# Transformer stack with block-sparse, memory attention, recurrent mixing and product-key experts

A Trainium2 kernel in raw Bass, and a series of changes to it. Each change is traced through the code, then its result is given.

Weights stream from HBM in 88 half-chunks through a four-slot ring; ScalarE copies each half into `whi`, GpSimd writes the remainder into `wlo`, and the PE multiplies both against activations that are also split, into `hThi` and `hTlo`. Each chunk's sums, `cmp` apart, collect in one of two pairs of PSUM banks, alternating by chunk, and ScalarE or VectorE takes them out. Between projections the PE transposes normalised rows, VectorE takes them out of PSUM, and the attention, compression, gating and top-16 stages run on the arena's regions. A final loop over 128 expert slices streams their weights through three slots. Counting semaphores such as `hi_ready`, `lo_ready`, `proj_done` and `takenA` order the engines.

## The inputs

The reference program's inputs, by name, type and shape:

~~~text
x: float32 [1, 256, 1024]
p: float32 [2, 1, 256, 256]
norm_gain: float32 [2, 1024]
moba_w_in: float32 [1, 1024, 4096]
moba_q_gain: float32 [1, 64]
moba_k_gain: float32 [1, 64]
moba_w_out: float32 [1, 1024, 1024]
nsa_w_in: float32 [1, 1024, 3632]
nsa_q_gain: float32 [1, 64]
nsa_k_gain: float32 [1, 3, 64]
nsa_cmp_pe: float32 [1, 2, 32, 64]
nsa_cmp_w1: float32 [1, 2, 2048, 256]
nsa_cmp_w2: float32 [1, 2, 256, 64]
nsa_w_out: float32 [1, 1024, 1024]
ple_w_proj: float32 [2, 256, 1024]
ple_gate_gain: float32 [2, 1024]
ple_w_gate: float32 [2, 1024, 1024]
mem_2: float32 [1, 256, 1024]
norm_mix_2: float32 [1, 1024]
w_in_2: float32 [1, 1024, 2560]
conv_w_2: float32 [1, 4, 512]
conv_b_2: float32 [1, 512]
gate_a_w_2: float32 [1, 8, 64, 64]
gate_a_b_2: float32 [1, 512]
gate_x_w_2: float32 [1, 8, 64, 64]
gate_x_b_2: float32 [1, 512]
lru_lambda_2: float32 [1, 512]
rel_bias_2: float32 [1, 8, 257]
norm_grp_a_2: float32 [1, 512]
norm_grp_b_2: float32 [1, 512]
w_out_2: float32 [1, 1024, 1024]
norm_cross_2: float32 [1, 1024]
norm_mem_2: float32 [1, 1024]
w_q_mem_2: float32 [1, 1024, 1024]
w_kv_mem_2: float32 [1, 1024, 2048]
w_o_mem_2: float32 [1, 1024, 1024]
norm_ffn_2: float32 [1, 1024]
w_query_2: float32 [1, 1024, 2048]
sub_keys_2: float32 [1, 8, 2, 128, 128]
expert_u_2: float32 [1, 16384, 1024]
expert_v_2: float32 [1, 16384, 1024]
norm_final_2: float32 [1024]
~~~

## The kernel

This version passes the check below. Parts that the changes do not touch are left out, as marked.

~~~python
import numpy as np
import concourse.bass as bass
from concourse import mybir
from contextlib import ExitStack
FP32 = mybir.dt.float32
F32R = mybir.dt.float32r
U32 = mybir.dt.uint32
ALU = mybir.AluOpType
ACT = mybir.ActivationFunctionType
AX = mybir.AxisListType
P = 128
T = 256
TT = T // P
D = 1024
KT = D // P
CW = 512
HEADS, HD = 16, 64
GROUPS = 4
EPS = 1e-6
NEG = -1e30
UC = CW // 2
UNIT = KT * UC
RING = 4
NCMP, CMP_LEN, CMP_STRIDE = 15, 32, 16
N_KEYS = 128
TOPK = 16
PH = 8
XRING = 3
XBODY = 6
SCALE = HD ** -0.5
MEM_HEADS, MEM_HD = 4, 256
STREAM = (["moba_in"] * 8 + ["moba_out"] * 2 + ["ple0"] * 2 + ["nsa_in"] * 7 + ["cmp"] * 2 + ["nsa_out"] * 2
          + ["ple1"] * 2 + ["mix_in"] * 5 + ["mix_out"] * 2 + ["mem_k"] * 2 + ["mem_v"] * 2 + ["mem_q"] * 2
          + ["mem_o"] * 2 + ["query"] * 4)
NCHUNK = len(STREAM)
def first_of(name):
    return STREAM.index(name)
TAKER = ["V" if s in ("moba_out", "nsa_out", "mix_out", "mem_o") else "-" if s == "cmp" else "A" for s in STREAM]
def taken_before(c, who):
    return 2 * sum(1 for s in TAKER[:max(c, 0)] if s == who)
def columns(**widths):
    at, out = 0, {}
    for name, w in widths.items():
        out[name] = (at, at + w)
        at += w
    return out, at
KEEP, NKEEP = columns(ident=128, iota=128, iota16=16)
TAB, NTAB = columns(cos=2 * 64, sin=2 * 64, cmp_cos=64, cmp_sin=64, causal=256, zeros=256,
                    cmp_mask=2 * 4 * 128, chunk_mask=256, half=2)
NORMS = ["norm0", "ple_gain0", "norm1", "ple_gain1", "mix", "grp", "mem", "cross", "ffn"]
SML, NSML = columns(**{n: 8 for n in NORMS}, moba_q=64, moba_k=64, nsa_q=64, nsa_k1=64, nsa_k2=64, nsa_k0=64,
                    conv_w=16, conv_b=4, gate_a_b=4, gate_x_b=4, lam=4, pe=32, pT=2 * 2 * 256)
FRT, NFRT = columns(bias=8 * 256, wp=2 * 2048, w2=256, glw=8 * 48, bd=2 * 4 * 128)
def build(nc, x_d, mem_d, keep_d, tab_d, sml_d, frt_d, final_d, w_d, sk_d, ex_d, out_d):
    ctx = ExitStack()
    with ctx:
        def sb(name, shape, dt=FP32):
            return ctx.enter_context(nc.sbuf_tensor(name, shape, dt))
        def sem(name):
            return ctx.enter_context(nc.semaphore(name))
# ... lines 61 to 78 left out
        R = arena[:, base:base + 8192]
        rows = R.rearrange("p (t n) -> p t n", t=TT)
        QT = arena[:, base + 8192:base + 10240].rearrange("p (b t) -> p b t", t=T)
        KTb = arena[:, base + 10240:base + 12288].rearrange("p (b t) -> p b t", t=T)
        OR = arena[:, base + 12288:base + 14336].rearrange("p (t n) -> p t n", t=TT)
        S = arena[:, base + 14336:base + 16384]
# ... lines 85 to 92 left out
        def tb(name, r=TAB, t=tab):
            return t[:, r[name][0]:r[name][1]]
        def sm(name):
            return tb(name, SML, sml)
        def fr(name):
            return frt[:, FRT[name][0]:FRT[name][1]]
# ... lines 99 to 115 left out
        gl = sc8[:, 96:192].rearrange("p (t n) -> p t n", t=TT)
        sp = gact[:, 1, 128:152].rearrange("p (a b) -> p a b", b=4)
        cosg = gact[:, 0, 0:64]
        sing = gact[:, 0, 64:128]
        bank = [ctx.enter_context(nc.psum_tensor(f"bank{i}", [P, 512], FP32)) for i in range(8)]
        w_loaded = [sem(f"w_loaded{i}") for i in range(RING)]
        x_loaded, tab_loaded, frt_loaded, mem_loaded = sem("x_loaded"), sem("tab_loaded"), sem("frt_loaded"), sem("mem_loaded")
        sk_loaded, final_loaded = sem("sk_loaded"), sem("final_loaded")
        hi_ready, lo_ready = sem("hi_ready"), sem("lo_ready")
        hThi_ready, hTlo_ready = sem("hThi_ready"), sem("hTlo_ready")
        ftlo_ready = sem("ftlo_ready")
        uhi_ready, ulo_ready, vhi_ready, vlo_ready, ghi_ready, glo_ready = (
            sem(n) for n in ("uhi_ready", "ulo_ready", "vhi_ready", "vlo_ready", "ghi_ready", "glo_ready"))
        hotA, hotG, hotB, x_kept = sem("hotA"), sem("hotG"), sem("hotB"), sem("x_kept")
        ex_loaded = [sem(f"ex_loaded{i}") for i in range(XRING)]
        proj_done, takenA, takenV = sem("proj_done"), sem("takenA"), sem("takenV")
        rows_ready, tr_done, tr_taken = sem("rows_ready"), sem("tr_done"), sem("tr_taken")
        ss_ready, var_ready, root_ready = sem("ss_ready"), sem("var_ready"), sem("root_ready")
        scale_ready = sem("scale_ready")
        s_done, m_ready, p_ready, pt_done, pt_ready, o_done, o_taken = (
            sem(n) for n in ("s_done", "m_ready", "p_ready", "pt_done", "pt_ready", "o_done", "o_taken"))
        ple_done, ple_taken = sem("ple_done"), sem("ple_taken")
        z_ready, gl_done, gl_exp = sem("z_ready"), sem("gl_done"), sem("gl_exp")
        ft_ready, hid_gelu, hidT_done, hidT_ready, cmp_done = (
            sem(n) for n in ("ft_ready", "hid_gelu", "hidT_done", "hidT_ready", "cmp_done"))
        kv_rows_ready, cmp_ready = sem("kv_rows_ready"), sem("cmp_ready")
        dup_done, dup_taken, ropes_done = sem("dup_done"), sem("dup_taken"), sem("ropes_done")
        lam_a, lam_v, xc_ready, ri_done, ri_exp, u_ready, t_ready, y_ready = (
            sem(n) for n in ("lam_a", "lam_v", "xc_ready", "ri_done", "ri_exp", "u_ready", "t_ready", "y_ready"))
        bias_ready, mem_used = sem("bias_ready"), sem("mem_used")
        sc_done, top_ready, g_exp = sem("sc_done"), sem("top_ready"), sem("g_exp")
        hot_ready, hot_used, wt_done, wt_taken = sem("hot_ready"), sem("hot_used"), sem("wt_done"), sem("wt_taken")
        a_done, a_gelu, g_ready, v_done = sem("a_done"), sem("a_gelu"), sem("g_ready"), sem("v_done")
        out_ready, out_stored = sem("out_ready"), sem("out_stored")
        vchain, achain = sem("vchain"), sem("achain")
        block = ctx.enter_context(nc.Block())
        odd_moba = [rows[:, b // 4, 256 * (b % 4):256 * (b % 4) + T] for b in range(8)]
        odd_nsa = [rows[:, b // 2, 1024 + 256 * (b % 2):1024 + 256 * (b % 2) + T] for b in range(4)]
        odd_nsa.append(rows[:, 0, 1536:1536 + T])
        odd_mix = [QT[:, 4 + b, :] for b in range(4)]
        def keys(parity, b, odd, nk):
            return (odd[b] if parity else KTb[:, b, :])[:, 0:nk]
        def group(jobs, out, gates=None):
            return dict(jobs=jobs, out=out, gates=gates)
# ... lines 160 to 216 left out
        def sum_of(j):
            at = 4 * (j["number"] % 3) + j["slot"]
            return sums[:, at:at + 1]
# ... lines 220 to 241 left out
        ACROSS = {c for c in range(NCHUNK) if STREAM[c] in ("mem_k", "mem_q", "query")
# ... lines 243 to 250 left out
        QP = R[:, 0:4096].rearrange("p (b t) -> p b t", b=16)
        SCR = R[:, 4096:8192].rearrange("p (t b n) -> p t b n", t=TT, b=16)
# ... lines 253 to 258 left out
        TS = S[:, 768:896].rearrange("p (h n) -> p h n", h=PH)
        POS = S[:, 896:1024].bitcast(U32).rearrange("p (h n) -> p h n", h=PH)
# ... lines 261 to 264 left out
        SEL = S[:, 1536:1920].rearrange("p (s n) -> p s n", s=3)
        E = S[:, 1920:2048].rearrange("p (h n) -> p h n", h=PH)
        FT = [b.rearrange("p t n -> p (t n)").rearrange("p (a m) -> p a m", a=16) for b in (OR, KTb)]
# ... lines 268 to 279 left out
        def tr_moba_k():
            for g, (t, h) in zip(tr_rows(rows[:, :, 1024:2048], KTb, None), ((t, h) for t in range(TT) for h in range(2))):
                odd = rows[:, h, 0:1024].rearrange("p (b q) -> p b q", b=4)[:, :, P * t:P * t + P]
                yield dict(g, odd=odd)
        def tr_nsa_q():
            for t in range(TT):
                for a in range(2):
                    yield dict(blocks=[rows[:, t, P * (4 * a + r):P * (4 * a + r) + P] for r in range(4)],
                               out=QT[:, 4 * a:4 * a + 4, P * t:P * t + P], gain=None, rows=1)
# ... lines 289 to 293 left out
        def tr_cmp_k():
            yield dict(blocks=[cmp_rows[:, 128:256]], out=KTb[:, 4:5, 0:P], gain=None, rows=1,
                       odd=odd_nsa[4][:, 0:P].unsqueeze(1))
        def tr_y():
            for t in range(TT):
                yield dict(blocks=[la[:, b, P * t:P * t + P] for b in range(4)],
                           out=OR[:, t, 0:512].rearrange("p (b n) -> p b n", b=4), gain=None, rows=1)
        def tr_sel(t):
            yield dict(blocks=[SEL[:, s, :] for s in range(3)], out=idxT[:, :, P * t:P * t + P], gain=None, rows=1)
        def parts_before(name):
            return sum(len(g) for n, g, _ in TR[:NAMES.index(name)] if n in SPLIT)
        def parts_all(name):
            return parts_before(name) + len(TR[NAMES.index(name)][1])
        SPLIT = dict(norm0="moba_in", moba_o="moba_out", ple0="ple0", norm1="nsa_in", nsa_o="nsa_out", ple1="ple1",
                     mix="mix_in", grp="mix_out", mem="mem_k", cross="mem_q", mem_o="mem_o", ffn="query")
        TR = [("norm0", list(tr_rows(x, hT, "norm0")), 2),
# ... lines 310 to 328 left out
        NAMES = [n for n, _, _ in TR]
        def tr_base(name):
            i = NAMES.index(name)
            return sum(len(g) for _, g, _ in TR[:i]), sum(r for _, _, r in TR[:i])
        def tr_all(name):
            return tr_base(name)[0] + len(TR[NAMES.index(name)][1])
        final = arena[:, 0:D]
        @block.sync
        def _(sp_):
            sp_.dma_start(x, x_d).then_inc(x_loaded, 16)
            sp_.dma_start(keep[:, :], keep_d).then_inc(tab_loaded, 16)
            sp_.dma_start(sml, sml_d).then_inc(tab_loaded, 16)
            def load(u):
                if u >= RING:
                    sp_.wait_ge(lo_ready, u - RING + 1)
                sp_.dma_start(slots[u % RING], w_d[u]).then_inc(w_loaded[u % RING], 16)
            for u in range(RING):
                load(u)
            sp_.dma_start(tab, tab_d).then_inc(frt_loaded, 16)
            sp_.dma_start(frt, frt_d).then_inc(frt_loaded, 16)
            for u in range(RING, 2 * NCHUNK):
                if u == 2 * first_of("mem_k"):
                    sp_.wait_ge(tr_done, tr_all("grp"))
                    sp_.wait_ge(y_ready, 1)
                    sp_.dma_start(OR, mem_d).then_inc(mem_loaded, 16)
                if u == 2 * first_of("query"):
                    sp_.wait_ge(o_done, FIRST_JOB[3] + len(PHASES[3]))
                    sp_.dma_start(subk.rearrange("p b n -> p (b n)"), sk_d).then_inc(sk_loaded, 16)
                load(u)
            sp_.wait_ge(wt_done, T // 4)
            for i in range(XRING):
                sp_.dma_start(xslots[i], ex_d[i]).then_inc(ex_loaded[i], 16)
            ex_rounds = ex_d[2:].rearrange("(g j) p n -> j g p n", j=XBODY)
            for i in range(XRING, 2 + XBODY):
                sp_.wait_ge(vlo_ready, i - XRING + 1)
                sp_.dma_start(xslots[i % XRING], ex_d[i]).then_inc(ex_loaded[i % XRING], 16)
            with sp_.Fori(1, (N_KEYS - 2) // XBODY) as g:
                for j in range(XBODY):
                    sp_.wait_ge(vlo_ready, g * XBODY + (2 + j - XRING + 1))
                    sp_.dma_start(xslots[(2 + j) % XRING], ex_rounds[j, bass.ds(g, 1)].rearrange("o p n -> (o p) n"))\
                       .then_inc(ex_loaded[(2 + j) % XRING], 16)
            sp_.wait_ge(a_done, N_KEYS)
            sp_.wait_ge(g_ready, N_KEYS)
            sp_.dma_start(final, final_d).then_inc(final_loaded, 16)
            sp_.wait_ge(out_ready, 1)
            sp_.dma_start(out_d, x).then_inc(out_stored, 16)
            sp_.wait_ge(out_stored, 16)
        def expert_loop(engine, iteration, with_round=False):
            for i in range(2 + XBODY):
                iteration(i, lambda s_, n, by=XBODY: engine.wait_ge(s_, n) if n > 0 else None)
            with engine.Fori(1, (N_KEYS - 2) // XBODY) as g:
                for i in range(2, 2 + XBODY):
                    iteration(i, lambda s_, n, by=XBODY: engine.wait_ge(s_, g * by + n), *((g,) if with_round else ()))
        @block.tensor
        def _(pe):
            mm = nc.tensor.matmul
            def transposes(name):
                groups, signals = tr_base(name)
                for i, g in enumerate(TR[NAMES.index(name)][1]):
# ... lines 388 to 393 left out
                    last.then_inc(tr_done, 1)
            def products(out, hi_pairs, lo_pairs, lo_wait):
                for k, (lhs, rhs) in enumerate(hi_pairs):
                    mm(out, lhs, rhs, start=(k == 0), stop=False)
                lo_wait()
                for k, (lhs, rhs) in enumerate(lo_pairs):
                    last = mm(out, lhs, rhs, start=False, stop=(k == len(lo_pairs) - 1))
                return last
            def project(c):
                if c >= 2:
                    if taken_before(c - 1, "A"):
                        pe.wait_ge(takenA, taken_before(c - 1, "A"))
                    if taken_before(c - 1, "V"):
                        pe.wait_ge(takenV, taken_before(c - 1, "V"))
                for half in range(2):
                    u = 2 * c + half
                    pe.wait_ge(hi_ready, u + 1)
                    wh, wl = (w[:, half, :].rearrange("p (k n) -> p k n", k=KT) for w in (whi, wlo))
                    for j in range(2):
                        if c in ACROSS:
                            out = bank[2 * (c % 2) + half][:, T * j:T * j + T]
                            hi = [(wh[:, k, P * j:P * j + P], h[:, k, :]) for k in range(KT) for h in (hThi, hTlo)]
                            lo = [(wl[:, k, P * j:P * j + P], hThi[:, k, :]) for k in range(KT)]
                        else:
                            out = bank[2 * (c % 2) + j][:, UC * half:UC * half + UC]
                            hi = [(h[:, k, P * j:P * j + P], wh[:, k, :]) for k in range(KT) for h in (hThi, hTlo)]
                            lo = [(hThi[:, k, P * j:P * j + P], wl[:, k, :]) for k in range(KT)]
                        last = products(out, hi, lo, lambda: pe.wait_ge(lo_ready, u + 1))
                    last.then_inc(proj_done, 1)
            def project_all(name):
                for c in range(first_of(name), first_of(name) + STREAM.count(name)):
                    project(c)
            def activations(name):
                pe.wait_ge(hThi_ready, parts_all(name))
                pe.wait_ge(hTlo_ready, parts_all(name))
            def ple(layer):
                if layer == 0:
                    pe.wait_ge(frt_loaded, 32)
                for half in range(2):
                    project(first_of(f"ple{layer}") + half)
                    for t in range(TT):
                        n = 4 * layer + 2 * half + t
                        if n >= 2:
                            pe.wait_ge(ple_taken, n - 1)
                        for k in range(2):
                            last = mm(bank[6 + t][:, :], pT[:, layer, k, P * t:P * t + P],
                                      wp[:, layer, k, CW * half:CW * half + CW], start=(k == 0), stop=(k == 1))
                        last.then_inc(ple_done, 1)
# ... lines 442 to 494 left out
            for i in range(7):
                project(c + i)
                if 1 <= i < 5:
                    pe.wait_ge(kv_rows_ready, 2)
                    pe.wait_ge(gl_exp, 1)
                    for n in (2 * i - 2, 2 * i - 1):
                        if n >= 2:
                            pe.wait_ge(dup_taken, 2 * (n - 1))
                        for t in range(TT):
                            last = nc.tensor.transpose(bank[6 + n % 2][:, P * t:P * t + P],
                                                       twice[:, t, P * n:P * n + P], ident)
                        last.then_inc(dup_done, 1)
            pe.wait_ge(dup_taken, 2 * 2 * GROUPS)
            for v in range(2):
                pe.wait_ge(ft_ready, v + 1)
                for half in range(2):
                    u = 2 * (first_of("cmp") + v) + half
                    pe.wait_ge(hi_ready, u + 1)
                    pe.wait_ge(lo_ready, u + 1)
                    wh, wl = (w[:, half, :].rearrange("p (a n) -> p a n", a=8) for w in (whi, wlo))
                    for i, (f, w) in enumerate(((FThi, wh), (FThi, wl), (FTlo, wh))):
                        if i == 2:
                            pe.wait_ge(ftlo_ready, v + 1)
                        for a in range(8):
                            last = mm(bank[6 + v][:, 0:256], f[:, 8 * half + a, :], w[:, a, :],
                                      start=(half == 0 and a == 0 and i == 0), stop=(half == 1 and a == 7 and i == 2))
                    last.then_inc(proj_done, 1)
                transposes(("nsa_q", "nsa_k")[v])
            for v in range(2):
                pe.wait_ge(hid_gelu, v + 1)
                for b in range(2):
                    last = nc.tensor.transpose(bank[6 + v][:, 256 + P * b:256 + P * b + P], hid[v][:, P * b:P * b + P], ident)
# ... lines 527 to 558 left out
            pe.wait_ge(takenA, taken_before(first_of("mix_out"), "A"))
            pe.wait_ge(bias_ready, 1)
            attention(2)
            transposes("grp")
# ... lines 563 to 579 left out
            for q in range(5):
                if q < 4:
                    project(first_of("query") + q)
                if q > 0:
                    pe.wait_ge(takenA, taken_before(first_of("query") + q, "A"))
                    for t in range(TT):
                        n = 2 * (q - 1) + t
                        if n >= 2:
                            pe.wait_ge(wt_taken, n - 1)
                        for b in range(4 * q - 4, 4 * q):
                            last = mm(bank[6 + n % 2][:, P * (b % 4):P * (b % 4) + P], QP[:, b, P * t:P * t + P],
# ... lines 591 to 599 left out
            with pe.Fori(0, T // 16) as g:
                for r in range(4):
                    pe.wait_ge(hotA, g * 4 + (r + 1))
                    pe.wait_ge(hotG, g * 4 + (r + 1))
                    pe.wait_ge(hotB, g * 4 + (r + 1))
                    pe.wait_ge(wt_taken, g * 4 + (r + 7))
                    for j in range(4):
                        last = mm(bank[6 + r % 2][:, P * j:P * j + P], onehot[:, r, 0, j, :], onehot[:, r, 1, j, :],
                                  start=True, stop=True)
                    last.then_inc(wt_done, 1)
            def act_tile(j):
                h, l = (w[:, j % 2, 0:D].rearrange("p (k n) -> p k n", k=KT) for w in (whi, wlo))
                return (bank[4 + j % 2][:, 0:T],
                        [(h[:, k, :], t[:, k, :]) for k in range(KT) for t in (hThi, hTlo)],
                        [(l[:, k, :], hThi[:, k, :]) for k in range(KT)])
            def out_tile(j, final):
                for t in range(TT):
                    for h in range(2):
# ... lines 618 to 623 left out
            def iteration(i, ge):
                ge(uhi_ready, i + 1)
                ge(a_gelu, i - 1)
                products(*act_tile(i), lambda: ge(ulo_ready, i + 1)).then_inc(a_done, 1)
                if i > 0:
                    ge(vlo_ready, i)
                    ge(glo_ready, i)
                    out_tile(i - 1, False)
            pe.wait_ge(wt_taken, T // 4 + 8)
            expert_loop(pe, iteration)
            pe.wait_ge(vlo_ready, N_KEYS)
            pe.wait_ge(glo_ready, N_KEYS)
            out_tile(N_KEYS - 1, True)
        @block.gpsimd
        def _(pool):
            G = nc.gpsimd
            before = {2 * first_of(chunk) + 2: stage for stage, chunk in SPLIT.items()}
            for u in range(2 * NCHUNK):
                if u in before:
                    n0 = parts_before(before[u])
                    for i, g in enumerate(TR[NAMES.index(before[u])][1]):
                        pool.wait_ge(hThi_ready, n0 + i + 1)
                        G.tensor_tensor(hTlo[g["at"]], hT[g["at"]], hThi[g["at"]], ALU.subtract).then_inc(hTlo_ready, 1)
                for v in range(2):
                    if u == 2 * (first_of("cmp") + v) + 2:
                        pool.wait_ge(ft_ready, v + 1)
                        G.tensor_tensor(FTlo, FT[v], FThi, ALU.subtract).then_inc(ftlo_ready, 1)
                pool.wait_ge(hi_ready, u + 1)
                G.tensor_tensor(wlo[:, u % 2, :], slots[u % RING], whi[:, u % 2, :], ALU.subtract).then_inc(lo_ready, 1)
            def gate_rows(r, gate):
                G.tensor_tensor(onehot[:, r, 0, 0:3], onehot[:, r, 0, 0:3], gate.unsqueeze(2).to_broadcast([P, 3, P]),
                                ALU.mult).then_inc(hotA, 1)
            gates = idxT[:, 2, :].rearrange("p (g r j) -> p r g j", r=4, j=4)
            pool.wait_ge(tr_taken, tr_all("sel1"))
            for r in range(4):
                pool.wait_ge(hot_ready, r + 1)
                gate_rows(r, gates[:, r, 0, 0:3])
            with pool.Fori(1, T // 16) as g:
                for r in range(4):
                    pool.wait_ge(hot_ready, g * 4 + (r + 1))
                    gate_rows(r, gates[:, r, bass.ds(g, 1), 0:3].rearrange("p g j -> p (g j)"))
        @block.scalar
        def _(act):
            A = nc.scalar.activation
            count = [0, 0, 0]
            def step(ins):
                count[0] += 1
                ins.then_inc(achain, 1)
                act.wait_ge(achain, count[0])
            def roots(n):
                count[1] += 1
                act.wait_ge(var_ready, count[1])
                A(root[:, 0:n], var[:, 0:n], ACT.Sqrt).then_inc(root_ready, 1)
            def squares(src, width, parts=1, scratch=S):
                for t in range(TT):
                    for q in range(parts):
                        last = A(scratch[:, 0:width], src[:, t, width * q:width * q + width], ACT.Square,
                                 accum_out=ss[:, parts * t + q:parts * t + q + 1])
                        if not (t == TT - 1 and q == parts - 1):
                            step(last)
                last.then_inc(ss_ready, 1)
            def split():
                u = count[2]
                if u == 2 * NCHUNK:
                    return
                count[2] += 1
                act.wait_ge(w_loaded[u % RING], 16 * (u // RING + 1))
                if u >= 2:
                    act.wait_ge(proj_done, u - 1)
                A(whi[:, u % 2, :], slots[u % RING], ACT.Copy).then_inc(hi_ready, 1)
            def split_on(c):
                split()
                split()
            def take(c, func=ACT.Copy, scale=1.0):
                if c not in ACROSS:
                    split_on(c)
                for j, dst in enumerate(destinations(c)):
                    if c in ACROSS:
                        split()
                    act.wait_ge(proj_done, 2 * c + (j + 1 if c in ACROSS else 2))
                    src = bank[2 * (c % 2) + j][:, :]
                    if c in ACROSS:
                        src = src.rearrange("p (b t) -> p b t", b=2)
                    if c == first_of("mix_in") + 3:
                        A(dst, src, func, scale=half_of[:, 0:1])
                        A(QT[:, 4 + 2 * j:6 + 2 * j, :], src, func, scale=half_of[:, 1:2]).then_inc(takenA, 1)
                    else:
                        A(dst, src, func, scale=scale if isinstance(scale, float) else scale[:, j:j + 1]).then_inc(takenA, 1)
            def take_all(name, func=ACT.Copy, scale=1.0):
                for c in range(first_of(name), first_of(name) + STREAM.count(name)):
                    take(c, func, scale)
# ... lines 715 to 724 left out
                    if i >= 2:
                        j, n = jobs[i - 2], n0 + i - 2
                        act.wait_ge(pt_done, n + 1)
                        if n >= 2:
                            act.wait_ge(o_done, n - 1)
                        A(PTsb[n % 2][:, 0:j["nk"] // P, :],
                          bank[4 + n % 2][:, 0:j["nk"]].rearrange("p (b q) -> p b q", q=P), ACT.Copy).then_inc(pt_ready, 1)
            act.wait_ge(x_loaded, 16)
            squares(x, D, scratch=OR[:, 0])
            roots(2)
            split()
            split()
            act.wait_ge(scale_ready, 1)
            for c in range(8):
                take(c, scale=x_scale)
                if 2 <= c < 6:
                    roots(HEADS)
            act.wait_ge(takenA, taken_before(first_of("moba_out"), "A"))
            act.wait_ge(tr_done, tr_all("moba_k"))
            A(rows[:, :, 1024:2048], rows[:, :, 3072:4096], ACT.Tanh, scale=0.5).then_inc(z_ready, 1)
            attention(0)
            for c in range(2):
# ... lines 747 to 828 left out
            for q in range(5):
                if q < 4:
                    take(first_of("query") + q)
                if q > 0:
                    for t in range(TT):
                        n = 2 * (q - 1) + t
                        act.wait_ge(sc_done, n + 1)
                        A(SCR[:, t, 4 * q - 4:4 * q, :], bank[6 + n % 2][:, :].rearrange("p (b n) -> p b n", b=4),
                          ACT.Copy).then_inc(wt_taken, 1)
            for t in range(TT):
                act.wait_ge(top_ready, t + 1)
# ... lines 840 to 843 left out
            def gate_row(r, gate):
                A(onehot[:, r, 0, 3, :], onehot[:, r, 0, 3, :], ACT.Copy, scale=gate).then_inc(hotG, 1)
            def w_out(r, to):
                A(to, bank[6 + r % 2][:, :].rearrange("p (t n) -> p t n", t=4), ACT.Copy).then_inc(wt_taken, 1)
            for r in range(4):
                act.wait_ge(hot_ready, r + 1)
                gate_row(r, gates[:, r, 0, 3:4])
                if r > 0:
                    act.wait_ge(wt_done, r)
                    w_out(r - 1, W4[:, r - 1, 0])
            with act.Fori(1, T // 16) as g:
                for r in range(4):
                    act.wait_ge(hot_ready, g * 4 + (r + 1))
                    gate_row(r, gates[:, r, bass.ds(g, 1), 3:4].rearrange("p g j -> p (g j)"))
                    act.wait_ge(wt_done, g * 4 + r)
                    before = W4[:, (r - 1) % 4]
                    w_out((r - 1) % 4, before[:, bass.ds(g - (1 if r == 0 else 0), 1)].rearrange("p g t n -> p (g t) n"))
            act.wait_ge(wt_done, T // 4)
            w_out(3, W4[:, 3, T // 16 - 1])
            def hi_u(i):
                A(whi[:, i % 2, 0:D], xslots[i % XRING][:, 0:D], ACT.Copy).then_inc(uhi_ready, 1)
            def gelu(i):
                A(gact[:, i % 2, :], bank[4 + i % 2][:, 0:T], ACT.Gelu_apprx_tanh).then_inc(a_gelu, 1)
            def hi_v(i):
                A(whi[:, i % 2, D:2 * D], xslots[i % XRING][:, D:2 * D], ACT.Copy).then_inc(vhi_ready, 1)
            def hi_g(i):
                A(ghi[:, i % 2, :], gact[:, i % 2, :], ACT.Copy).then_inc(ghi_ready, 1)
            def loaded(i, ge):
                ge(ex_loaded[i % XRING], 16 * (i // XRING + 1), by=16 * XBODY // XRING)
# ... lines 873 to 887 left out
            expert_loop(act, iteration)
            finish_tile(N_KEYS - 1, lambda s_, n: act.wait_ge(s_, n))
            act.wait_ge(y_ready, 2)
            squares(x, D)
            roots(2)
        @block.vector
        def _(dve):
            V = nc.vector
            count = [0, 0]
            def step(ins):
                count[0] += 1
                ins.then_inc(vchain, 1)
                dve.wait_ge(vchain, count[0])
# ... lines 901 to 909 left out
            squared = [0]
            def row_norm(src, dst, width, parts, signal=rows_ready):
                squared[0] += 1
                dve.wait_ge(ss_ready, squared[0])
# ... lines 914 to 926 left out
            def take_transposed(name):
                n0 = tr_base(name)[0]
                for i, g in enumerate(TR[NAMES.index(name)][1]):
                    n = n0 + i
                    nb = len(g["blocks"])
                    dve.wait_ge(tr_done, n + 1)
                    src = bank[4 + n % 2][:, 0:P * nb].rearrange("p (b q) -> p b q", b=nb)
                    if "odd" in g:
                        V.tensor_scalar(g["out"], src, half_of[:, 0:1], None, ALU.mult)
                        if len(g["odd"].shape) == 4:
                            src = src.rearrange("p (a b) q -> p a b q", a=2)
                        V.tensor_scalar(g["odd"], src, half_of[:, 1:2], None, ALU.mult).then_inc(tr_taken, 1)
                    elif g["gain"] is None:
                        V.tensor_copy(g["out"], src).then_inc(tr_taken, 1)
                    else:
                        V.tensor_tensor(g["out"], src, g["gain"].unsqueeze(2).to_broadcast([P, nb, P]),
                                        ALU.mult).then_inc(tr_taken, 1)
                    if name in SPLIT:
                        dve.wait_ge(tr_taken, n + 1)
                        V.tensor_copy(hThi[g["at"]], hT[g["at"]]).then_inc(hThi_ready, 1)
                dve.wait_ge(tr_taken, tr_all(name))
            def head_norm_rope(seg, n, gain, cos, sin, last_signal=None):
                k = n * HD
                step(V.tensor_tensor(S[:, 0:k].rearrange("p (h d) -> p h d", h=n), seg, seg, ALU.mult))
                step(V.tensor_reduce(ss[:, 0:n], S[:, 0:k].rearrange("p (h d) -> p h d", h=n), AX.X, ALU.add))
                V.tensor_tensor(cosg, cos, gain, ALU.mult)
                V.tensor_tensor(sing[:, 0:32], sin[:, 0:32], gain[:, 32:64], ALU.mult)
                step(V.tensor_tensor(sing[:, 32:64], sin[:, 32:64], gain[:, 0:32], ALU.mult))
                rsqrt(n, 1.0 / HD)
                step(V.tensor_tensor(seg, seg, rinv[:, 0:n].unsqueeze(2).to_broadcast([P, n, HD]), ALU.mult))
                a = S[:, 0:k].rearrange("p (h d) -> p h d", h=n)
                b = S[:, 1024:1024 + k].rearrange("p (h d) -> p h d", h=n)
                V.tensor_tensor(a, seg, cosg.unsqueeze(1).to_broadcast([P, n, HD]), ALU.mult)
                V.tensor_tensor(b[:, :, 0:32], seg[:, :, 32:64], sing[:, 0:32].unsqueeze(1).to_broadcast([P, n, 32]), ALU.mult)
                step(V.tensor_tensor(b[:, :, 32:64], seg[:, :, 0:32], sing[:, 32:64].unsqueeze(1).to_broadcast([P, n, 32]), ALU.mult))
                last = V.tensor_tensor(seg, a, b, ALU.add)
                if last_signal is None:
                    step(last)
                else:
                    last.then_inc(last_signal, 1)
            def attention(phase):
# ... lines 968 to 976 left out
                def issue(ins):
                    count[0] += 1
                    ins.then_inc(vchain, 1)
# ... lines 980 to 1018 left out
                dve.wait_ge(vchain, count[0])
            def silu_gate(layer, zcol, at):
                dve.wait_ge(z_ready, layer + 1)
                z = rows[:, :, zcol:zcol + 1024]
# ... lines 1023 to 1026 left out
            def add_to_x(name):
                for i in range(2):
                    c = first_of(name) + i
                    for t in range(TT):
                        dve.wait_ge(proj_done, 2 * c + 2)
                        at = slice(CW * i, CW * i + CW)
                        V.tensor_tensor(x[:, t, at], x[:, t, at], bank[2 * (c % 2) + t][:, :], ALU.add).then_inc(takenV, 1)
                dve.wait_ge(takenV, taken_before(first_of(name) + 2, "V"))
            def ple(layer):
                c0 = first_of(f"ple{layer}")
                for half in range(2):
                    for t in range(TT):
                        dve.wait_ge(ple_done, 4 * layer + 2 * half + t + 1)
                        dve.wait_ge(takenA, taken_before(c0 + half, "A") + t + 1)
                        g = rows[:, t, CW * half:CW * half + CW]
                        at = slice(CW * half, CW * half + CW)
                        step(V.scalar_tensor_tensor(g, g, 1.0, bank[6 + t][:, :], ALU.add, ALU.mult))
                        V.scalar_tensor_tensor(x[:, t, at], g, 0.5, x[:, t, at], ALU.mult, ALU.add).then_inc(ple_taken, 1)
                dve.wait_ge(ple_taken, 4 * layer + 4)
            dve.wait_ge(x_loaded, 16)
# ... lines 1047 to 1073 left out
            for v in range(2):
                V.memset(FT[v], 0.0)
            def rope(at, n, gain, chunk, t):
                dve.wait_ge(takenA, taken_before(first_of("nsa_in") + chunk + 1, "A"))
                seg = rows[:, t, at:at + HD * n].rearrange("p (h d) -> p h d", h=n)
                head_norm_rope(seg, n, sm(gain), cosT[:, t, :], sinT[:, t, :])
            def blocks(n):
                v, g = n // GROUPS, n % GROUPS
                pe_tab = sm("pe")[:, 16 * v:16 * v + 16]
                dve.wait_ge(dup_done, n + 1)
                for b in range(2):
                    lo = slice(HD * b, HD * b + HD)
                    full = bank[6 + n % 2][lo, b:b + 1]
                    src = bass.AP(full.tensor, full.offset, [full.ap[0], [2, 16], [CMP_STRIDE, NCMP]])
                    V.tensor_tensor(FT[v][lo, :, 32 * g:32 * g + NCMP], src,
                                    pe_tab[lo, :].unsqueeze(2).to_broadcast([HD, 16, NCMP]), ALU.add).then_inc(dup_taken, 1)
            dve.wait_ge(takenA, taken_before(first_of("nsa_in") + 1, "A"))
            for t in range(TT):
# ... lines 1092 to 1104 left out
            blocks(6)
            blocks(7)
            rope(2048, GROUPS, "nsa_k2", 4, 0)
            rope(2048, GROUPS, "nsa_k2", 4, 1)
            dve.sem_inc(rows_ready, 2)
            dve.wait_ge(dup_taken, 2 * 2 * GROUPS)
            for v in range(2):
                dve.wait_ge(proj_done, 2 * (first_of("cmp") + v))
                V.tensor_copy(FThi, FT[v]).then_inc(ft_ready, 1)
                if v == 1:
                    dve.wait_ge(ftlo_ready, 2)
                take_transposed(("nsa_q", "nsa_k")[v])
            for v in range(2):
                dve.wait_ge(cmp_done, v + 1)
                step(V.tensor_copy(cmp_rows[:, HD * v:HD * v + HD], bank[6 + v][:, 0:HD]))
            head_norm_rope(cmp_rows[:, 0:HD].unsqueeze(1), 1, sm("nsa_k0"), tb("cmp_cos"), tb("cmp_sin"))
            step(V.tensor_copy(cmp_rows[:, 128:256].rearrange("p (b d) -> p b d", b=2),
                               cmp_rows[:, 0:HD].unsqueeze(1).to_broadcast([P, 2, HD])))
            dve.sem_inc(cmp_ready, 1)
            dve.sem_inc(rows_ready, 1)
# ... lines 1125 to 1151 left out
            last = V.scalar_tensor_tensor(bias, bias, 1.0 / SCALE, tb("chunk_mask").unsqueeze(1).to_broadcast([P, 8, 256]),
                                          ALU.mult, ALU.add)
            last.then_inc(bias_ready, 1)
            dve.wait_ge(bias_ready, 1)
            take_transposed("mix")
            step(V.memset(xpad[:, :, 0:3], 0.0))
# ... lines 1158 to 1205 left out
            take_transposed("ffn")
            def top16(src, values, index):
                n = len(src)
                for i in range(n):
# ... lines 1210 to 1223 left out
            for n in range(8):
                q, t = n // 2, n % 2
                dve.wait_ge(wt_taken, n + 1)
                top16(*([buf[:, t, b, :] for b in range(4 * q, 4 * q + 4)] for buf in (SCR, V16, I16u)))
            step(V.tensor_copy(I16, I16u))
            for t in range(TT):
# ... lines 1230 to 1233 left out
                top16([cand[:, h].rearrange("p a b -> p (a b)") for h in range(PH)], [TS[:, h, :] for h in range(PH)],
                      [POS[:, h, :] for h in range(PH)])
                V.tensor_tensor(E, TS, TS[:, :, 0:1].to_broadcast([P, PH, 16]), ALU.subtract).then_inc(top_ready, 1)
                pos = POS.rearrange("p h n -> p (h n)")
                V.tensor_scalar(K1u, pos, 4, None, ALU.logical_shift_right)
# ... lines 1239 to 1258 left out
            def hot_rows(r, i1, i2):
                for s, index, ready in ((0, i1, hot_ready), (1, i2, hotB)):
                    V.tensor_tensor(onehot[:, r, s], iota4, index.unsqueeze(2).to_broadcast([P, 4, P]),
                                    ALU.is_equal).then_inc(ready, 1)
            idx4 = idxT.rearrange("p s (g r j) -> p s r g j", r=4, j=4)
            dve.wait_ge(lo_ready, 2 * NCHUNK)
            for r in range(4):
                hot_rows(r, idx4[:, 0, r, 0], idx4[:, 1, r, 0])
            with dve.Fori(1, T // 16) as g:
                for r in range(4):
                    dve.wait_ge(wt_done, g * 4 + (r - 3))
                    hot_rows(r, *(idx4[:, s, r, bass.ds(g, 1)].rearrange("p g j -> p (g j)") for s in range(2)))
            Wg = arena[:, :]
            def finish_tile(i, ge, weights):
# ... lines 1273 to 1275 left out
                V.tensor_tensor(wlo[:, i % 2, D:2 * D], xslots[i % XRING][:, D:2 * D], whi[:, i % 2, D:2 * D],
                                ALU.subtract).then_inc(vlo_ready, 1)
                ge(ghi_ready, i + 1)
                V.tensor_tensor(glo[:, i % 2, :], gact[:, i % 2, :], ghi[:, i % 2, :], ALU.subtract).then_inc(glo_ready, 1)
            rounds = arena[:, T:T + 126 * T].rearrange("p (g i t) -> p i g t", i=XBODY, t=T)
            def iteration(i, ge, g=None):
                ge(uhi_ready, i + 1)
                V.tensor_tensor(wlo[:, i % 2, 0:D], xslots[i % XRING][:, 0:D], whi[:, i % 2, 0:D],
                                ALU.subtract).then_inc(ulo_ready, 1)
                if i > 0:
                    finish_tile(i - 1, ge, Wg[:, T * (i - 1):T * i] if g is None
                                else rounds[:, i - 2, bass.ds(g, 1)].rearrange("p g t -> p (g t)"))
            dve.wait_ge(wt_taken, T // 4 + 8)
            expert_loop(dve, iteration, with_round=True)
            finish_tile(N_KEYS - 1, lambda s_, n: dve.wait_ge(s_, n), Wg[:, T * (N_KEYS - 1):])
# ... lines 1291 to 1302 left out
def constant_tables():
    tab, kept = np.zeros((P, NTAB), np.float32), np.zeros((P, NKEEP), np.float32)
    def put(name, a):
        to, at = (kept, KEEP[name]) if name in KEEP else (tab, TAB[name])
        to[:, at[0]:at[1]] = np.asarray(a, np.float32).reshape(P, -1)
# ... lines 1308 to 1310 left out
    def turn(pos):
        ang = pos.astype(np.float32)[..., None] * freq
        c, s = np.cos(ang), np.sin(ang)
        return np.concatenate([c, c], -1), np.concatenate([-s, s], -1)
# ... lines 1315 to 1332 left out
    put("iota", np.tile(np.arange(P), (P, 1)))
    put("half", np.stack([np.arange(P) < HD, np.arange(P) >= HD], 1))
    put("iota16", np.tile(np.arange(16), (P, 1)))
    return tab, kept
def kernel(**inputs):
# ... lines 1338 to 1340 left out
    def tiles(a):
        return np.ascontiguousarray(a.reshape(TT, P, -1).transpose(1, 0, 2))
    def chunk(w):
        return w.reshape(KT, P, CW).transpose(1, 0, 2).reshape(P, KT * CW)
    def chunks(w):
        return [chunk(w[:, i:i + CW]) for i in range(0, w.shape[1], CW)]
# ... lines 1347 to 1357 left out
    def put(name, a):
        sml[:, SML[name][0]:SML[name][1]] = a.reshape(P, -1)
# ... lines 1360 to 1365 left out
    for name, g in dict(moba_q=f["moba_q_gain"][0], moba_k=f["moba_k_gain"][0], nsa_q=f["nsa_q_gain"][0],
                        nsa_k1=f["nsa_k_gain"][0, 1], nsa_k2=f["nsa_k_gain"][0, 2],
                        nsa_k0=f["nsa_k_gain"][0, 0]).items():
        put(name, np.tile(g, (P, 1)))
# ... lines 1370 to 1376 left out
    def put_front(name, a):
        frt[:, FRT[name][0]:FRT[name][1]] = a.reshape(P, -1)
# ... lines 1379 to 1392 left out
    arrays = dict(x_in=tiles(f["x"][0]), mem_in=tiles(f["mem_2"][0]), keep_in=kept, tab_in=tab, sml_in=sml, frt_in=frt,
                  final_in=np.tile(f["norm_final_2"], (P, 1)),
# ... lines 1395 to 1397 left out
    args = [nc.dram_tensor(n, a.shape, FP32, kind="ExternalInput").ap() for n, a in arrays.items()]
    out = nc.dram_tensor("out", (P, TT, D), FP32, kind="ExternalOutput").ap()
# ... lines 1400 to 1403 left out
~~~

## The check

Each version is built for the chip and then run in the instruction-level simulator with its race detector on. The run must end, and the outputs must be finite and agree with the reference within bounds. A version can fail by a data race (a PSUM bank conflict among them), a semaphore race, a deadlock, NaN or inf, wrong values, a read of memory that it has not written, or a refusal by the build. The simulator fills memory that was never written with NaN and refuses most reads of bytes that still belong to an earlier tile.

## Change 1, to the kernel above

~~~diff
--- before.py
+++ after.py
@@ -122,7 +122,8 @@
         x_loaded, tab_loaded, frt_loaded, mem_loaded = sem("x_loaded"), sem("tab_loaded"), sem("frt_loaded"), sem("mem_loaded")
         sk_loaded, final_loaded = sem("sk_loaded"), sem("final_loaded")
         hi_ready, lo_ready = sem("hi_ready"), sem("lo_ready")
-        hThi_ready, hTlo_ready = sem("hThi_ready"), sem("hTlo_ready")
+        hThi_ready = sem("hThi_ready")
+        hTlo_pool, hTlo_dve = sem("hTlo_pool"), sem("hTlo_dve")
         ftlo_ready = sem("ftlo_ready")
         uhi_ready, ulo_ready, vhi_ready, vlo_ready, ghi_ready, glo_ready = (
             sem(n) for n in ("uhi_ready", "ulo_ready", "vhi_ready", "vlo_ready", "ghi_ready", "glo_ready"))
@@ -409,23 +410,33 @@
                     u = 2 * c + half
                     pe.wait_ge(hi_ready, u + 1)
                     wh, wl = (w[:, half, :].rearrange("p (k n) -> p k n", k=KT) for w in (whi, wlo))
-                    for j in range(2):
-                        if c in ACROSS:
-                            out = bank[2 * (c % 2) + half][:, T * j:T * j + T]
-                            hi = [(wh[:, k, P * j:P * j + P], h[:, k, :]) for k in range(KT) for h in (hThi, hTlo)]
-                            lo = [(wl[:, k, P * j:P * j + P], hThi[:, k, :]) for k in range(KT)]
-                        else:
-                            out = bank[2 * (c % 2) + j][:, UC * half:UC * half + UC]
-                            hi = [(h[:, k, P * j:P * j + P], wh[:, k, :]) for k in range(KT) for h in (hThi, hTlo)]
-                            lo = [(hThi[:, k, P * j:P * j + P], wl[:, k, :]) for k in range(KT)]
-                        last = products(out, hi, lo, lambda: pe.wait_ge(lo_ready, u + 1))
+                    parts = ((wh, hThi), (wl, hThi), (wh, hTlo))
+                    order = ([(i, j) for j in range(2) for i in range(3)] if c in ACROSS
+                             else [(i, j) for i in range(3) for j in range(2)])
+                    for i, j in order:
+                        w, h = parts[i]
+                        if i == 1 and j == 0:
+                            pe.wait_ge(lo_ready, u + 1)
+                        if i == 2 and stage[0] is not None:
+                            pe.wait_ge(hTlo_pool, parts_all(stage[0]) // 2)
+                            pe.wait_ge(hTlo_dve, parts_all(stage[0]) // 2)
+                            stage[0] = None
+                        for k in range(KT):
+                            first, final = i == 0 and k == 0, i == 2 and k == KT - 1
+                            if c in ACROSS:
+                                last = mm(bank[2 * (c % 2) + half][:, T * j:T * j + T], w[:, k, P * j:P * j + P],
+                                          h[:, k, :], start=first, stop=final)
+                            else:
+                                last = mm(bank[2 * (c % 2) + j][:, UC * half:UC * half + UC],
+                                          h[:, k, P * j:P * j + P], w[:, k, :], start=first, stop=final)
                     last.then_inc(proj_done, 1)
+            stage = [None]
             def project_all(name):
                 for c in range(first_of(name), first_of(name) + STREAM.count(name)):
                     project(c)
             def activations(name):
                 pe.wait_ge(hThi_ready, parts_all(name))
-                pe.wait_ge(hTlo_ready, parts_all(name))
+                stage[0] = name
             def ple(layer):
                 if layer == 0:
                     pe.wait_ge(frt_loaded, 32)
@@ -641,9 +652,9 @@
             for u in range(2 * NCHUNK):
                 if u in before:
                     n0 = parts_before(before[u])
-                    for i, g in enumerate(TR[NAMES.index(before[u])][1]):
+                    for i, g in enumerate(TR[NAMES.index(before[u])][1][:2]):
                         pool.wait_ge(hThi_ready, n0 + i + 1)
-                        G.tensor_tensor(hTlo[g["at"]], hT[g["at"]], hThi[g["at"]], ALU.subtract).then_inc(hTlo_ready, 1)
+                        G.tensor_tensor(hTlo[g["at"]], hT[g["at"]], hThi[g["at"]], ALU.subtract).then_inc(hTlo_pool, 1)
                 for v in range(2):
                     if u == 2 * (first_of("cmp") + v) + 2:
                         pool.wait_ge(ft_ready, v + 1)
@@ -731,9 +742,9 @@
                           bank[4 + n % 2][:, 0:j["nk"]].rearrange("p (b q) -> p b q", q=P), ACT.Copy).then_inc(pt_ready, 1)
             act.wait_ge(x_loaded, 16)
             squares(x, D, scratch=OR[:, 0])
-            roots(2)
             split()
             split()
+            roots(2)
             act.wait_ge(scale_ready, 1)
             for c in range(8):
                 take(c, scale=x_scale)
@@ -945,6 +956,10 @@
                         dve.wait_ge(tr_taken, n + 1)
                         V.tensor_copy(hThi[g["at"]], hT[g["at"]]).then_inc(hThi_ready, 1)
                 dve.wait_ge(tr_taken, tr_all(name))
+                if name in SPLIT:
+                    dve.wait_ge(hThi_ready, parts_all(name))
+                    for g in TR[NAMES.index(name)][1][2:]:
+                        V.tensor_tensor(hTlo[g["at"]], hT[g["at"]], hThi[g["at"]], ALU.subtract).then_inc(hTlo_dve, 1)
             def head_norm_rope(seg, n, gain, cos, sin, last_signal=None):
                 k = n * HD
                 step(V.tensor_tensor(S[:, 0:k].rearrange("p (h d) -> p h d", h=n), seg, seg, ALU.mult))
~~~

The change computes `hTlo` half on GpSimd and half on VectorE with separate semaphores, defers the PE's wait for it to the third product pass of `project`, and moves two `split` calls before `roots(2)`. Two things are to be checked: whether the deferred `hTlo_pool` and `hTlo_dve` waits cover every `hTlo` read without a cycle, and whether each PSUM sum in `project` survives its bank's other `start=True` matmuls.

`activations` stores the stage, and the first `i == 2` pass of the following `project` waits for `hTlo_pool` and `hTlo_dve` at `parts_all(stage[0]) // 2`. The sixteen blocks of `hT` go four to a 512-column bank, so a stage has four parts; the slices `[:2]` and `[2:]` raise each semaphore by two per stage, as the thresholds do. In `project`, `hTlo` appears only in `parts[2]`, behind that wait; `act_tile` reads it later, after the query chunks have waited for the `ffn` stage. For a stage at chunk c, GpSimd first needs `hi_ready` 2c + 2; ScalarE's `split` of unit 2c + 1 waits for `proj_done` 2c, all from earlier chunks. Units 0 and 1 have no such wait and now precede `roots(2)`. None of these steps, nor VectorE's half, which follows the stage's transposes, waits on chunk c's third pass.

The Trainium skill's page "PSUM — Partial Sum Buffer" says that a starting matmul clears the written bits of its whole 2 KiB bank, not the data. Outside `ACROSS` the two `j` use different banks, and half 1 starts after half 0's sums are complete. In `ACROSS` both `j` share a bank, but `order` puts `j` outermost: all 24 matmuls of `j` 0 precede the start of `j` 1. Every sum survives.

Verdict: it passes the check.

Result: the version passed the check.

## Change 2, on top of change 1

~~~diff
--- before.py
+++ after.py
@@ -124,7 +124,7 @@
         hi_ready, lo_ready = sem("hi_ready"), sem("lo_ready")
         hThi_ready = sem("hThi_ready")
         hTlo_pool, hTlo_dve = sem("hTlo_pool"), sem("hTlo_dve")
-        ftlo_ready = sem("ftlo_ready")
+        ftlo_pool, ftlo_dve = sem("ftlo_pool"), sem("ftlo_dve")
         uhi_ready, ulo_ready, vhi_ready, vlo_ready, ghi_ready, glo_ready = (
             sem(n) for n in ("uhi_ready", "ulo_ready", "vhi_ready", "vlo_ready", "ghi_ready", "glo_ready"))
         hotA, hotG, hotB, x_kept = sem("hotA"), sem("hotG"), sem("hotB"), sem("x_kept")
@@ -140,12 +140,12 @@
         ft_ready, hid_gelu, hidT_done, hidT_ready, cmp_done = (
             sem(n) for n in ("ft_ready", "hid_gelu", "hidT_done", "hidT_ready", "cmp_done"))
         kv_rows_ready, cmp_ready = sem("kv_rows_ready"), sem("cmp_ready")
-        dup_done, dup_taken, ropes_done = sem("dup_done"), sem("dup_taken"), sem("ropes_done")
+        dup_done, dup_taken = sem("dup_done"), sem("dup_taken")
         lam_a, lam_v, xc_ready, ri_done, ri_exp, u_ready, t_ready, y_ready = (
             sem(n) for n in ("lam_a", "lam_v", "xc_ready", "ri_done", "ri_exp", "u_ready", "t_ready", "y_ready"))
-        bias_ready, mem_used = sem("bias_ready"), sem("mem_used")
+        bias_ready = sem("bias_ready")
         sc_done, top_ready, g_exp = sem("sc_done"), sem("top_ready"), sem("g_exp")
-        hot_ready, hot_used, wt_done, wt_taken = sem("hot_ready"), sem("hot_used"), sem("wt_done"), sem("wt_taken")
+        hot_ready, wt_done, wt_taken = sem("hot_ready"), sem("wt_done"), sem("wt_taken")
         a_done, a_gelu, g_ready, v_done = sem("a_done"), sem("a_gelu"), sem("g_ready"), sem("v_done")
         out_ready, out_stored = sem("out_ready"), sem("out_stored")
         vchain, achain = sem("vchain"), sem("achain")
@@ -525,7 +525,7 @@
                     wh, wl = (w[:, half, :].rearrange("p (a n) -> p a n", a=8) for w in (whi, wlo))
                     for i, (f, w) in enumerate(((FThi, wh), (FThi, wl), (FTlo, wh))):
                         if i == 2:
-                            pe.wait_ge(ftlo_ready, v + 1)
+                            pe.wait_ge((ftlo_pool, ftlo_dve)[half], v + 1)
                         for a in range(8):
                             last = mm(bank[6 + v][:, 0:256], f[:, 8 * half + a, :], w[:, a, :],
                                       start=(half == 0 and a == 0 and i == 0), stop=(half == 1 and a == 7 and i == 2))
@@ -648,7 +648,7 @@
         @block.gpsimd
         def _(pool):
             G = nc.gpsimd
-            before = {2 * first_of(chunk) + 2: stage for stage, chunk in SPLIT.items()}
+            before = {2 * first_of(chunk) + (2 if first_of(chunk) else 1): stage for stage, chunk in SPLIT.items()}
             for u in range(2 * NCHUNK):
                 if u in before:
                     n0 = parts_before(before[u])
@@ -658,7 +658,7 @@
                 for v in range(2):
                     if u == 2 * (first_of("cmp") + v) + 2:
                         pool.wait_ge(ft_ready, v + 1)
-                        G.tensor_tensor(FTlo, FT[v], FThi, ALU.subtract).then_inc(ftlo_ready, 1)
+                        G.tensor_tensor(FTlo[:, 0:8], FT[v][:, 0:8], FThi[:, 0:8], ALU.subtract).then_inc(ftlo_pool, 1)
                 pool.wait_ge(hi_ready, u + 1)
                 G.tensor_tensor(wlo[:, u % 2, :], slots[u % RING], whi[:, u % 2, :], ALU.subtract).then_inc(lo_ready, 1)
             def gate_rows(r, gate):
@@ -1126,8 +1126,11 @@
             for v in range(2):
                 dve.wait_ge(proj_done, 2 * (first_of("cmp") + v))
                 V.tensor_copy(FThi, FT[v]).then_inc(ft_ready, 1)
+                dve.wait_ge(ft_ready, v + 1)
+                V.tensor_tensor(FTlo[:, 8:16], FT[v][:, 8:16], FThi[:, 8:16], ALU.subtract).then_inc(ftlo_dve, 1)
                 if v == 1:
-                    dve.wait_ge(ftlo_ready, 2)
+                    dve.wait_ge(ftlo_pool, 2)
+                    dve.wait_ge(ftlo_dve, 2)
                 take_transposed(("nsa_q", "nsa_k")[v])
             for v in range(2):
                 dve.wait_ge(cmp_done, v + 1)
~~~

The change divides `FTlo` between GpSimd and VectorE with separate semaphores, moves GpSimd's first-stage `hTlo` work one unit earlier, and drops three semaphores. Two things are to be checked: whether the PE's wait for each `half` covers exactly the `FTlo` blocks that half reads, and whether `FT[v]` and `FThi` stay unchanged until both engines' subtractions have read them.

For `a` from 0 to 7 the PE reads `f[:, 8 * half + a, :]`: blocks 0–7 in half 0 and 8–15 in half 1. At `i == 2` half 0 waits for `ftlo_pool` and half 1 for `ftlo_dve`, each at `v + 1`. GpSimd writes `FTlo[:, 0:8]` and VectorE `FTlo[:, 8:16]`, one increment each per `v`. With `first_of("cmp")` 19, GpSimd gets there at `u` 40 and 42, after units 39 and 41, whose splits need `proj_done` 38 and 40, all from before that `v`. Each half waits for its own blocks, without a cycle. The first stage's `hTlo` work at `u == 1` comes after unit 0's `lo_ready` 1 and waits for `hThi_ready`, which precedes chunk 0, so it closes no cycle either.

VectorE's subtraction waits for `ft_ready`, so its copy into `FThi` is complete. `FThi` is overwritten for `v` 1 only after `proj_done` 40, both halves of `v` 0, whose third passes had waited for `ftlo_pool` 1 and `ftlo_dve` 1. In between, `tr_nsa_q` writes `QT`, at 8192–10240 of the arena region, while `FT` lies in `KTb` and `OR`, from 10240 up. For `v` 1 both semaphores must reach 2 before `take_transposed` of `"nsa_k"`. Both sources hold until read.

Verdict: it passes the check.

Result: the version passed the check.

## Change 3, on top of change 1

~~~diff
--- before.py
+++ after.py
@@ -410,25 +410,22 @@
                     u = 2 * c + half
                     pe.wait_ge(hi_ready, u + 1)
                     wh, wl = (w[:, half, :].rearrange("p (k n) -> p k n", k=KT) for w in (whi, wlo))
-                    parts = ((wh, hThi), (wl, hThi), (wh, hTlo))
-                    order = ([(i, j) for j in range(2) for i in range(3)] if c in ACROSS
-                             else [(i, j) for i in range(3) for j in range(2)])
-                    for i, j in order:
-                        w, h = parts[i]
-                        if i == 1 and j == 0:
+                    for i, (w, h) in enumerate(((wh, hThi), (wl, hThi), (wh, hTlo))):
+                        if i == 1:
                             pe.wait_ge(lo_ready, u + 1)
                         if i == 2 and stage[0] is not None:
                             pe.wait_ge(hTlo_pool, parts_all(stage[0]) // 2)
                             pe.wait_ge(hTlo_dve, parts_all(stage[0]) // 2)
                             stage[0] = None
-                        for k in range(KT):
-                            first, final = i == 0 and k == 0, i == 2 and k == KT - 1
-                            if c in ACROSS:
-                                last = mm(bank[2 * (c % 2) + half][:, T * j:T * j + T], w[:, k, P * j:P * j + P],
-                                          h[:, k, :], start=first, stop=final)
-                            else:
-                                last = mm(bank[2 * (c % 2) + j][:, UC * half:UC * half + UC],
-                                          h[:, k, P * j:P * j + P], w[:, k, :], start=first, stop=final)
+                        for j in range(2):
+                            for k in range(KT):
+                                first, final = i == 0 and k == 0, i == 2 and k == KT - 1
+                                if c in ACROSS:
+                                    last = mm(bank[2 * (c % 2) + half][:, T * j:T * j + T], w[:, k, P * j:P * j + P],
+                                              h[:, k, :], start=first, stop=final, skip_group_check=True)
+                                else:
+                                    last = mm(bank[2 * (c % 2) + j][:, UC * half:UC * half + UC],
+                                              h[:, k, P * j:P * j + P], w[:, k, :], start=first, stop=final)
                     last.then_inc(proj_done, 1)
             stage = [None]
             def project_all(name):
@@ -648,7 +645,7 @@
         @block.gpsimd
         def _(pool):
             G = nc.gpsimd
-            before = {2 * first_of(chunk) + 2: stage for stage, chunk in SPLIT.items()}
+            before = {2 * first_of(chunk) + (2 if first_of(chunk) else 1): stage for stage, chunk in SPLIT.items()}
             for u in range(2 * NCHUNK):
                 if u in before:
                     n0 = parts_before(before[u])
~~~

The change makes `project` run each product pass over both `j` for all chunks, passes `skip_group_check=True` for `ACROSS` chunks, and moves GpSimd's first-stage `hTlo` work one unit earlier. Two things are to be checked: whether GpSimd, entering that stage at `u == 1`, still supplies every `lo_ready` the PE needs, and whether each `ACROSS` output's partial sum survives the other `j`'s `start=True` in the same bank.

At `u == 0` GpSimd writes `wlo` and raises `lo_ready` to 1. At `u == 1` it waits for `hThi_ready` 1 and 2, raises `hTlo_pool` to 2, then writes unit 1's `wlo` for `lo_ready` 2. Half 0 of chunk 0 needs `lo_ready` 1 and `hTlo_pool` 2; half 1 needs `lo_ready` 2. `hThi_ready` comes from VectorE after the `norm0` transposes and needs neither, so this place holds.

For `mem_k`, `mem_q` and `query`, all in `ACROSS`, both `j` write `bank[2 * (c % 2) + half]`: columns 0–255 and 256–511 of one 2 KiB bank, on all 128 partitions. Pass `i` 0 sums eight products for `j` 0; then `j` 1, `k` 0 has `start=True`. The Trainium skill's page "PSUM — Partial Sum Buffer" says that this clears the written bits of the whole bank. Pass 1 returns to `j` 0 with `start=False`, finds its bits clear and overwrites. The `wh`·`hThi` sum, the main term, is lost; `j` 0 keeps only the two remainder products, while `j` 1 is complete. `skip_group_check=True` leaves `start` as it is, so ScalarE takes out wrong keys and queries.

Verdict: it gives wrong values.

Result: the version gave wrong values.

~~~text
output 0 (1, 256, 1024): relative error 8.348e-01 (under 2e-2 is asked for); farthest at (0, 41, 484): 19.385595321655273 for -15.30666732788086
~~~
